# A change to a kernel

A Trainium2 kernel in Tile. Each change is traced through the code before it is run; then its result is given, and at the end why.

## The inputs

From the reference program:

~~~python
D_MODEL = 1024
BATCH = 1
SEQ = 256
DEPTH = 1
FOX_HEADS = 8
FOX_HEAD_DIM = 64
FOX_WIDTH = FOX_HEADS * FOX_HEAD_DIM
RET_HEADS = 4
RET_HEAD_DIM = 128
RET_WIDTH = RET_HEADS * RET_HEAD_DIM
MIX_WIDTH = FOX_WIDTH + RET_WIDTH
D_FF = 4 * D_MODEL
Q_BLOCK = 128
RET_CHUNK = 128
ROPE_BASE = 10000.0
EPS = 1e-6
N_MOD = 6
IN_COLS = 4 * FOX_WIDTH + FOX_HEADS + 4 * RET_WIDTH
DEPTH_2 = 2
NSA_HEADS = 8
NSA_KV_GROUPS = 2
NSA_HPG = NSA_HEADS // NSA_KV_GROUPS
NSA_HEAD_DIM = 64
NSA_WIDTH = NSA_HEADS * NSA_HEAD_DIM
NSA_KV_WIDTH = NSA_KV_GROUPS * NSA_HEAD_DIM
NSA_N_KV = 6
CMP_BLOCK = 32
CMP_STRIDE = 16
SEL_BLOCK = 64
SEL_TOP_N = 16
WINDOW = 512
NSA_QBLOCK = 64
POOL_WINDOWS = (2, 4, 8, 16)
POOL_GROUPS = len(POOL_WINDOWS)
POOL_WIDTH = D_MODEL - NSA_WIDTH
POOL_GROUP_DIM = POOL_WIDTH // POOL_GROUPS
A_IN = NSA_WIDTH + NSA_N_KV * NSA_KV_WIDTH + 3 * NSA_HEADS + POOL_WIDTH
GLA_HEADS = 4
GLA_KEY_WIDTH = D_MODEL // 2
GLA_VAL_WIDTH = D_MODEL
GLA_GATE_RANK = 16
def setup_inputs(seed=0):
    out = dict(first_inputs(seed))
    for name, value in second_inputs(seed + 1).items():
        if name != "x":
            out[name + "_2"] = value
    return out
def setup_inputs(seed=0):
    import zlib
    import numpy as np
    out = dict(_drawn_inputs(seed))
    spreads = {}
    factors = {'q_norm_gain': 8.0,
     'k_norm_gain': 8.0,
     'fox_out_gain': 8.0,
     'ret_out_gain': 7.239,
     'a_cmp_pos_2': 7.672,
     'a_cmp_b1_2': 54.69,
     'c_gate_b_2': 5.543}
    for name, (base, spread) in spreads.items():
        noise = np.random.default_rng([zlib.crc32(name.encode()), seed]).standard_normal(out[name].shape)
        drawn = base * np.exp(spread * noise) if base else spread * noise
        out[name] = __import__('jax').numpy.asarray(drawn.astype(out[name].dtype))
    for name, factor in factors.items():
        out[name] = (out[name] * factor).astype(out[name].dtype)
    return out
~~~

## The kernel

This version passes the check below.

~~~python
import math
from contextlib import ExitStack
import numpy as np
import concourse.bass as bass
import concourse.tile as tile
from concourse import mybir
from concourse._compat import with_exitstack
F32 = mybir.dt.float32
F32R = mybir.dt.float32r
BF16 = mybir.dt.bfloat16
U8 = mybir.dt.uint8
AF = mybir.ActivationFunctionType
ALU = mybir.AluOpType
AX = mybir.AxisListType
PSUM = bass.MemoryType.PSUM
P = 128
D = 1024
KT = 8
ALPHA = 4 ** 0.25
EPS = 1e-6
LN_EPS = 1e-5
NEG = -1e30
UNIT = 1088
C_ID, C_TRI, C_ONE, C_BTRI, C_SUF, C_MASK, C_GLA = (128 * i for i in range(7))
C_CMPA = 896
C_CMPM = C_CMPA + 32
C_END = C_CMPM + 32
V_C = 0
V_BADA = V_C + 8
V_GMIX = V_BADA + 48
V_GQ = V_GMIX + 8
V_GK = V_GQ + 1
V_BF = V_GK + 1
V_LN = V_BF + 8
V_PSC = V_LN + 64
V_NG = V_PSC + 4
V_POS = V_NG + 8
V_B1 = V_POS + 32
V_END = V_B1 + 2
@with_exitstack
def net(ctx: ExitStack, tc: tile.TileContext, a: dict, out: bass.AP):
    nc = tc.nc
    nc.scalar.preload_act_table_set("natural_log_exp_and_others")
    one = ctx.enter_context(tc.tile_pool(name="one", bufs=1))
    wp = ctx.enter_context(tc.tile_pool(name="wp", bufs=1))
    sp = ctx.enter_context(tc.tile_pool(name="sp", bufs=1))
    ps = ctx.enter_context(tc.tile_pool(name="ps", bufs=1, space=PSUM))
    uid = [0]
    def nm(s):
        uid[0] += 1
        return f"{s}_{uid[0]}"
    def b4(dt=F32, s="b4"):
        return sp.tile([P, 1056], dt, tag="b4", bufs=10, name=nm(s))[:, :1024]
    def b2(dt=F32, s="b2"):
        return sp.tile([P, 512], dt, tag="b2", bufs=14, name=nm(s))
    def aug():
        return sp.tile([P, 1056], F32, tag="b4", bufs=10, name=nm("aug")).rearrange("p (j h n) -> p j h n", j=2, h=8)
    def sm(n, s="sm", dt=F32, p=P):
        return sp.tile([P, n], dt, tag="sm%d" % (32 if n <= 32 else 128), bufs=24 if n <= 32 else 5, name=nm(s))[:p]
    def xt(s="x"):
        return sp.tile([P, 1024], F32, tag="x", bufs=2, name=nm(s))
    def actT(s):
        return sp.tile([P, KT, 256], F32R, tag="actT", bufs=4, name=nm(s))
    def bankA(s="pa"):
        return ps.tile([P, 512], F32, tag="A", bufs=4, name=nm(s))
    def bankL(s="pl"):
        return ps.tile([P, 512], F32, tag="L", bufs=2, name=nm(s))
    def bankT(s="pt"):
        return ps.tile([P, 512], F32, tag="T", bufs=2, name=nm(s))
    V, S, G, T = nc.vector, nc.scalar, nc.gpsimd, nc.tensor
    def tt(o, x, y, op, e=None):
        (e or V).tensor_tensor(o, x, y, op=op)
    def mm(o, l, r, start, stop):
        T.matmul(o, l, r, start=start, stop=stop)
    def mm3(o, lhs, rhs, start, stop):
        (lh, ll), (rh, rl) = lhs, rhs
        mm(o, lh, rl, start, False)
        mm(o, ll, rh, False, False)
        mm(o, lh, rh, False, stop)
    cst = one.tile([P, C_END], F32, name="cst")
    vec = one.tile([P, V_END], F32, name="vec")
    xs = [xt("x0"), xt("x1")]
    nc.sync.dma_start(vec, a["vec"])
    for t in range(2):
        nc.sync.dma_start(xs[t], a["x"][t * P:(t + 1) * P, :])
    nc.sync.dma_start(cst, a["cst"])
    ident = cst[:, C_ID:C_ID + P]
    tri = cst[:, C_TRI:C_TRI + P]
    ones = cst[:, C_ONE:C_ONE + P]
    identb = one.tile([P, P], BF16, name="identb")
    maskb = one.tile([P, P], BF16, name="maskb")
    glam = one.tile([P, P], U8, name="glam")
    G.tensor_copy(identb, ident)
    G.tensor_copy(maskb, cst[:, C_MASK:C_MASK + P])
    G.tensor_copy(glam, cst[:, C_GLA:C_GLA + P])
    def load(src, n, ada=False):
        raw = wp.tile([P, 1024 if ada else UNIT], F32, tag="rada" if ada else "raw", bufs=2 if ada else 3, name=nm("raw"))
        nc.sync.dma_start(raw[:, :n], src)
        return raw[:, :n]
    def unit(src, n, e=None, wide=False):
        if wide:
            raw = b4(s="wraw")[:, :n]
            nc.sync.dma_start(raw, src)
        else:
            raw = load(src, n)
        hi = wp.tile([P, UNIT], F32R, tag="wh", bufs=7, name=nm("wh"))[:, :n]
        lo = wp.tile([P, UNIT], F32R, tag="wl", bufs=7, name=nm("wl"))[:, :n]
        S.copy(hi, raw)
        tt(lo, raw, hi.bitcast(F32), ALU.subtract, e)
        return hi, lo
    def rstd(v, n):
        y = sm(n, "rs")
        w = sm(n, "rw")
        S.activation(w, v, AF.Ln)
        S.activation(y, w, AF.Exp, scale=-0.5)
        if n == 1:
            V.tensor_scalar(w, y, y, v, op0=ALU.mult, op1=ALU.mult)
        else:
            tt(w, y, y, ALU.mult)
            tt(w, w, v, ALU.mult)
        V.tensor_scalar(w, w, -0.5, 1.5, op0=ALU.mult, op1=ALU.add)
        r = sm(n, "rr")
        tt(r, y, w, ALU.mult)
        return r
    def bc(v, n):
        return v.unsqueeze(2).to_broadcast([v.shape[0], v.shape[1], n])
    def g3(x, k):
        return x.rearrange("p (k n) -> p k n", k=k)
    def transposes(src, n=4):
        pt = bankT()
        for i in range(n):
            T.transpose(pt[:, i * P:(i + 1) * P], src[:, i * P:(i + 1) * P], ident)
        return pt
    def split_T(src, t, hi, lo, g=None, b=None, k0=0, nk=8):
        for h in range(nk // 4):
            pt = g3(transposes(src[:, h * 512:(h + 1) * 512]), 4)
            ks = slice(k0 + 4 * h, k0 + 4 * h + 4)
            ho, lo_ = hi[:, ks, t * P:(t + 1) * P], lo[:, ks, t * P:(t + 1) * P]
            if g is None:
                S.copy(ho, pt)
                tt(lo_, pt, ho.bitcast(F32), ALU.subtract)
                continue
            h32 = g3(b2(s="h32"), 4)
            tt(h32, pt, bc(g[:, ks], P), ALU.mult)
            if b is not None:
                tt(h32, h32, bc(b[:, ks], P), ALU.add)
            S.copy(ho, h32)
            tt(lo_, h32, ho.bitcast(F32), ALU.subtract)
    def pair(hi, lo, k, t):
        return hi[:, k, t * P:(t + 1) * P], lo[:, k, t * P:(t + 1) * P]
    class Units:
        def __init__(self, src, idx, ncol, nk):
            self.src, self.idx, self.ncol, self.nk, self.got = src, idx, ncol, nk, {}
        def get(self, k):
            u = k // self.nk
            if u not in self.got:
                hi, lo = unit(self.src[self.idx + u, :, :self.nk * self.ncol], self.nk * self.ncol)
                self.got[u] = (g3(hi, self.nk), g3(lo, self.nk))
            hi, lo = self.got[u]
            return hi[:, k % self.nk], lo[:, k % self.nk]
    def proj_ts(h, us, t, bank=bankA):
        acc = bank("pj")
        for k in range(KT):
            mm3(acc[:, :us.ncol], pair(*h, k, t), us.get(k), k == 0, k == KT - 1)
        return acc
    def proj_ws(h, src, idx, bank=bankA):
        acc = bank("pw")
        for j in range(2):
            hi, lo = unit(src[idx + j, :, :1024], 1024)
            hi, lo = g3(hi, KT), g3(lo, KT)
            o = acc[:, j * 256:(j + 1) * 256]
            for k in range(KT):
                mm(o, hi[:, k], h[1][:, k], k == 0, False)
                mm(o, lo[:, k], h[0][:, k], False, False)
                mm(o, hi[:, k], h[0][:, k], False, k == KT - 1)
        return g3(acc, 2)
    cs = one.tile([P, 8], F32, name="cs")
    e8 = sm(8)
    S.activation(e8, vec[:, V_C:V_C + 8], AF.Exp, scale=-1.0)
    V.tensor_scalar(e8, e8, 1.0, None, op0=ALU.add)
    r8 = sm(8)
    V.reciprocal(r8, e8)
    tt(cs, vec[:, V_C:V_C + 8], r8, ALU.mult)
    modb = one.tile([P, 32], F32, name="modb")
    for i, j in enumerate((0, 1, 3, 4)):
        V.tensor_scalar(modb[:, i * 8:(i + 1) * 8], vec[:, V_BADA + j * 8:V_BADA + j * 8 + 8],
                        1.0 if j in (1, 4) else 0.0, None, op0=ALU.add)
    modc = one.tile([P, 32], F32, name="modc")
    def rms_scale(x, t):
        junk = b4(s="sq")
        ss = sm(1)
        S.activation(junk, x, AF.Square, accum_out=ss)
        v = sm(1)
        V.tensor_scalar(v, ss, 1.0 / D, EPS, op0=ALU.mult, op1=ALU.add)
        return rstd(v, 1)
    xnT = [b4(s="xnT") for _ in range(2)]
    for t in range(2):
        r = rms_scale(xs[t], t)
        xn = b4(s="xn")
        S.activation(xn, xs[t], AF.Identity, scale=r)
        for h in range(2):
            pt = transposes(xn[:, h * 512:(h + 1) * 512])
            S.copy(xnT[t][:, h * 512:(h + 1) * 512], pt)
    hA = (actT("hAh"), actT("hAl"))
    ffw = one.tile([P, 64], F32, name="ffw")
    nc.sync.dma_start(ffw, a["w_ff"])
    accs = {}
    ffp = bankT("ffp")
    h32s = {}
    def modulate(kb):
        raws = [b4(s="rada") for _ in range(2)]
        for i in range(2):
            nc.sync.dma_start(raws[i], a["w_ada_m"][kb, i])
        accA = sm(256, "ada")
        for k in range(KT):
            w = g3(raws[k // 4], 4)[:, k % 4]
            if k == 0:
                V.tensor_scalar(accA, w, cs[:, 0:1], None, op0=ALU.mult)
            else:
                V.scalar_tensor_tensor(accA, w, cs[:, k:k + 1], accA, op0=ALU.mult, op1=ALU.add)
        pm = bankT("pm")
        for j in range(2):
            mm(pm[:, j:j + 1], accA[:, j * P:(j + 1) * P], ones[:, 0:1], True, True)
        for j in range(2):
            tt(modc[:, j * 8 + kb:j * 8 + kb + 1], pm[:, j:j + 1], modb[:, j * 8 + kb:j * 8 + kb + 1], ALU.add)
        h32 = h32s[kb] = sm(256, "h32")
        for t in range(2):
            S.activation(h32[:, t * P:(t + 1) * P], xnT[t][:, kb * P:(kb + 1) * P], AF.Identity,
                         scale=modc[:, 8 + kb:9 + kb], bias=modc[:, kb:kb + 1])
        S.copy(hA[0][:, kb], h32)
        tt(hA[1][:, kb], h32, hA[0][:, kb].bitcast(F32), ALU.subtract)
    def project(kb):
        wa = unit(a["w_in_a"][kb, :, :1024], 1024, G, True)
        wb = unit(a["w_in_a"][kb, :, 1024:1536], 512, G)
        cols = [(w[0][:, c * 512:(c + 1) * 512], w[1][:, c * 512:(c + 1) * 512])
                for w, n in ((wa, 2), (wb, 1)) for c in range(n)]
        for t in range(2):
            for c in range(3):
                if kb == 0:
                    accs[t, c] = bankA("acc") if c < 2 else bankL("acc")
                mm3(accs[t, c], pair(*hA, kb, t), cols[c], kb == 0, kb == KT - 1)
        mm(ffp[0:8, 0:256], ffw[:, kb * 8:kb * 8 + 8], h32s.pop(kb), kb == 0, kb == KT - 1)
    modulate(0)
    for kb in range(KT):
        if kb + 1 < KT:
            modulate(kb + 1)
        project(kb)
    def ada_vec(i, e):
        acc = b4(s="ada")
        for k in range(KT):
            raw = load(a["w_ada_r"][i, k], 1024, True)
            c = cs[:, k:k + 1]
            if k == 0:
                e.tensor_scalar(acc, raw, c, None, op0=ALU.mult)
            elif e is V:
                e.scalar_tensor_tensor(acc, raw, c, acc, op0=ALU.mult, op1=ALU.add)
            else:
                e.tensor_scalar(raw, raw, c, None, op0=ALU.mult)
                tt(acc, acc, raw, ALU.add, e)
        return acc
    def gate_bc(i, j, e):
        acc = ada_vec(i, e)
        for h in range(2):
            row = b2(s="row")[0:1]
            nc.sync.dma_start(row, a["b_gate"][j:j + 1, h * 512:(h + 1) * 512])
            tt(acc[0:1, h * 512:(h + 1) * 512], acc[0:1, h * 512:(h + 1) * 512], row, ALU.add)
        g = b4(s="gate")
        for h in range(2):
            pt = bankT("pg")
            mm(pt, ones, acc[:, h * 512:(h + 1) * 512], True, True)
            S.copy(g[:, h * 512:(h + 1) * 512], pt)
        return g
    def mod_cols(i, j, e):
        acc = ada_vec(i, e)
        pt = bankT("pm")
        for k in range(KT):
            mm(pt[:, k:k + 1], acc[:, k * P:(k + 1) * P], ones[:, 0:1], True, True)
        tt(modc[:, j * 8:j * 8 + 8], pt[:, :8], modb[:, j * 8:j * 8 + 8], ALU.add)
    gq = one.tile([P, 1], F32, name="gq")
    V.tensor_scalar(gq[0:64], vec[0:64, V_GQ:V_GQ + 1], 0.125, None, op0=ALU.mult)
    V.tensor_scalar(gq[64:66], vec[64:66, V_GQ:V_GQ + 1], 1.0, None, op0=ALU.mult)
    logf, fqT, fkT, fv = {}, {}, {}, {}
    def fox_in(t):
        fft = sm(P, "fft", p=8)
        V.tensor_copy(fft, ffp[0:8, t * P:(t + 1) * P])
        res = aug()
        for j in range(2):
            G.memset(res[:, j, :, 64 + j], 1.0)
            S.copy(res[:, j, :, 0:64], g3(accs[t, j], 8))
        fv[t] = b2(s="fv")
        V.tensor_copy(fv[t], accs[t, 2])
        pc = bankT("cum")
        T.transpose(pc[:, 8:16], fft, ident[0:8, 0:8])
        z = sm(8)
        tt(z, pc[:, 8:16], vec[:, V_BF:V_BF + 8], ALU.add)
        w = sm(8)
        S.activation(w, z, AF.Abs)
        S.activation(w, w, AF.Exp, scale=-1.0)
        S.activation(w, w, AF.Ln, bias=1.0)
        lf = one.tile([P, 8], F32, name=f"logf{t}")
        V.scalar_tensor_tensor(lf, z, 0.0, w, op0=ALU.min, op1=ALU.subtract)
        logf[t] = lf
        ss = sm(16)
        for j in range(2):
            sq = b2(s="sq")
            S.activation(g3(sq, 8), res[:, j, :, 0:64], AF.Square)
            V.tensor_reduce(ss[:, j * 8:j * 8 + 8], g3(sq, 8), axis=AX.X, op=ALU.add)
        v = sm(16)
        V.tensor_scalar(v, ss, 1.0 / 64, EPS, op0=ALU.mult, op1=ALU.add)
        r = rstd(v, 16)
        pc = bankT("cum")
        mm(pc[:, :8], tri, lf, True, t == 0)
        if t == 1:
            mm(pc[:, :8], ones, logf[0], False, True)
        for j in range(2):
            x = res[:, j]
            if j == 0:
                V.tensor_copy(x[:, :, 65], pc[:, :8])
            else:
                V.tensor_scalar(x[:, :, 64], pc[:, :8], -1.0, None, op0=ALU.mult)
            tt(x[:, :, 0:64], x[:, :, 0:64], bc(r[:, j * 8:j * 8 + 8], 64), ALU.mult)
        for j, (d, g) in enumerate(((fqT, gq), (fkT, vec[:, V_GK:V_GK + 1]))):
            d[t] = b4(s="fT")
            for h in range(2):
                pt = bankT("fpt")
                for i in range(4):
                    T.transpose(pt[0:66, i * P:(i + 1) * P], res[:, j, 4 * h + i, :], ident)
                S.activation(d[t][0:66, h * 512:(h + 1) * 512], pt[0:66, :], AF.Identity, scale=g[0:66])
    mixed = (actT("mxh"), actT("mxl"))
    gmix = vec[:, V_GMIX:V_GMIX + 8]
    def sigmoid(src, s):
        o = b2(s=s)
        S.activation(o, src, AF.Exp, scale=-1.0)
        S.activation(o, o, AF.Ln, bias=1.0)
        S.activation(o, o, AF.Exp, scale=-1.0)
        return o
    def fox_core(t):
        nk = t + 1
        hb = 4 // nk
        rs = sm(8)
        o = bankA("fo")
        for b in range(8 // hb):
            lg = bankL("lg")
            lg4 = lg.rearrange("p (h k n) -> p h k n", h=hb, k=nk)
            for i in range(hb):
                h = b * hb + i
                for k in range(nk):
                    mm(lg4[:, i, k], fqT[t][0:66, h * P:(h + 1) * P], fkT[k][0:66, h * P:(h + 1) * P], i + k == 0, False)
            mm(lg4[:, :, t], identb, maskb[:, None, :].to_broadcast([P, hb, P]), False, True)
            nmx = sm(4)
            V.tensor_reduce(nmx[:, :hb], g3(lg, hb), axis=AX.X, op=ALU.max, negate=True)
            p = b2(s="p")
            for i in range(hb):
                h = b * hb + i
                S.activation(g3(p, hb)[:, i], g3(lg, hb)[:, i], AF.Exp, bias=nmx[:, i:i + 1],
                             accum_out=rs[:, h:h + 1])
            pt = transposes(p)
            pT = b2(s="pT")
            V.tensor_copy(pT, pt)
            for i in range(hb):
                h = b * hb + i
                for k in range(nk):
                    j = i * nk + k
                    mm(o[:, h * 64:(h + 1) * 64], pT[:, j * P:(j + 1) * P], fv[k][:, h * 64:(h + 1) * 64],
                       k == 0, k == t)
        ri = sm(8)
        V.reciprocal(ri, rs)
        sq = b2(s="sq")
        S.activation(sq, o, AF.Square)
        ss = sm(8)
        V.tensor_reduce(ss, g3(sq, 8), axis=AX.X, op=ALU.add)
        tt(ss, ss, ri, ALU.mult)
        tt(ss, ss, ri, ALU.mult)
        V.tensor_scalar(ss, ss, 1.0 / 64, EPS, op0=ALU.mult, op1=ALU.add)
        r = rstd(ss, 8)
        tt(r, r, ri, ALU.mult)
        fo = b2(s="fo")
        tt(g3(fo, 8), g3(o, 8), bc(r, 64), ALU.mult)
        return fo
    def fox_out(t, fo, fog):
        tt(fo, fo, sigmoid(fog, "sf"), ALU.mult)
        split_T(fo, t, *mixed, g=gmix, k0=0, nk=4)
    rope = b2(s="rope")
    nc.sync.dma_start(rope, a["rope"])
    dec = b4(s="dec")
    nc.sync.dma_start(dec, a["dec"])
    rT, rv = {}, {}
    def ret_rope(t, j, acc):
        cosf = rope[:, t * 256:t * 256 + P][:, None, :].to_broadcast([P, 4, P])
        sinf = rope[:, t * 256 + P:t * 256 + 2 * P]
        x = g3(acc, 4)
        o, w = b2(s="rp"), b2(s="rw")
        tt(g3(o, 4), x, cosf, ALU.mult)
        for h in range(2):
            d, s_ = slice(h * 64, h * 64 + 64), slice(64 - h * 64, 128 - h * 64)
            tt(g3(w, 4)[:, :, d], x[:, :, s_], sinf[:, d][:, None, :].to_broadcast([P, 4, 64]), ALU.mult)
        tt(o, o, w, ALU.add, G)
        pt = transposes(o)
        rT[t, j] = b2(s="rT")
        S.copy(rT[t, j], pt)
    def ret_core(t):
        sts = []
        for m in range(t + 1):
            st = bankL("st")
            for h in range(4):
                hs = slice(h * P, (h + 1) * P)
                mm(st[:, hs], rT[m, 1][:, hs], rT[t, 0][:, hs], True, True)
            sb = b2(s="st")
            tt(g3(sb, 4), g3(st, 4), g3(dec, 4)[:, :, (t - m) * P:(t - m + 1) * P], ALU.mult)
            sts.append(sb)
        o = bankA("ro")
        for h in range(4):
            hs = slice(h * P, (h + 1) * P)
            for m in range(t + 1):
                mm(o[:, hs], sts[m][:, hs], rv[m][:, hs], m == 0, m == t)
        return head_rms(o, 4, 1.0 / P, EPS)
    def head_rms(o, nh, inv, eps):
        sq = b2(s="sq")
        S.activation(sq, o, AF.Square)
        ss = sm(nh)
        V.tensor_reduce(ss, g3(sq, nh), axis=AX.X, op=ALU.add)
        V.tensor_scalar(ss, ss, inv, eps, op0=ALU.mult, op1=ALU.add)
        r = rstd(ss, nh)
        ro = b2(s="ro")
        tt(g3(ro, nh), g3(o, nh), bc(r, 512 // nh), ALU.mult)
        return ro
    def ret_out(t, ro, rg):
        s = sigmoid(rg, "sr")
        tt(s, s, rg, ALU.mult)
        tt(ro, ro, s, ALU.mult)
        split_T(ro, t, *mixed, g=gmix, k0=4, nk=4)
    for t in range(2):
        fox_in(t)
    grp = [Units(a["w_in_b"], 4 * i, 512, 2) for i in range(5)]
    fo, ro = {}, {}
    for t in range(2):
        fo[t] = fox_core(t)
    for j in range(2):
        for t in range(2):
            ret_rope(t, j, proj_ts(hA, grp[j], t))
    for t in range(2):
        acc = proj_ts(hA, grp[2], t)
        rv[t] = b2(s="rv")
        S.copy(rv[t], acc)
    gm = gate_bc(0, 0, V)
    for t in range(2):
        ro[t] = ret_core(t)
    mod_cols(1, 2, V)
    mod_cols(2, 3, V)
    for t in range(2):
        fox_out(t, fo[t], proj_ts(hA, grp[3], t))
    for t in range(2):
        ret_out(t, ro[t], proj_ts(hA, grp[4], t))
    def out_part(src, m, ks):
        us = [unit(src[k], 1024) for k in ks]
        for t in range(2):
            acc = [bankA("wo") for _ in range(2)]
            for (hi, lo), k in zip(us, ks):
                for c in range(2):
                    cs_ = slice(c * 512, (c + 1) * 512)
                    mm3(acc[c], pair(*m, k, t), (hi[:, cs_], lo[:, cs_]), k == ks[0], k == ks[-1])
            yield t, acc
    def mlp(w1a, w1b, w2, h, done):
        NTS = 2
        LATE = 3
        uT = {}
        def relu2(src):
            r = b2(s="relu")
            S.activation(r, src, AF.Relu)
            u = b2(s="sq")
            tt(u, r, r, ALU.mult, G)
            return u
        for t in range(2):
            for p in range(NTS):
                if t == 0:
                    uT[p] = (b2(F32R, "uh"), b2(F32R, "ul"))
                    uT[p, "w"] = Units(w1a, 2 * p, 256, 4)
                acc = proj_ts(h, uT[p, "w"], t, bankL)
                r = sm(256, "ur")
                S.activation(r, acc[:, :256], AF.Relu)
                tt(r, r, r, ALU.mult, G)
                pt = g3(transposes(r, 2)[:, :256], 2)
                ho, lo = (g3(x, 2)[:, :, t * P:(t + 1) * P] for x in uT[p])
                S.copy(ho, pt)
                tt(lo, pt, ho.bitcast(F32), ALU.subtract)
        def m1(p):
            acc = proj_ws(h, w1b, 2 * (p - NTS), bankL)
            u = relu2(acc.rearrange("p a n -> p (a n)"))
            uT[p] = (b2(F32R, "uh"), b2(F32R, "ul"))
            S.copy(uT[p][0], u)
            tt(uT[p][1], u, uT[p][0].bitcast(F32), ALU.subtract)
        ws = {}
        acc = {}
        def m2(p, t):
            for j in range(2):
                f = 2 * p + j
                if f not in ws:
                    ws[f] = unit(w2[f], 1024)
                hi, lo = ws[f]
                sl = slice(j * 256 + t * P, j * 256 + (t + 1) * P)
                for c in range(2):
                    if (t, c) not in acc:
                        acc[t, c] = bankA("m2")
                    cs_ = slice(c * 512, (c + 1) * 512)
                    mm3(acc[t, c], (uT[p][0][:, sl], uT[p][1][:, sl]), (hi[:, cs_], lo[:, cs_]), f == 0, f == 31)
        for p in range(16):
            if p + 2 < 16 and p + 2 >= NTS:
                m1(p + 2)
            if p < 16 - LATE:
                for t in range(2):
                    m2(p, t)
        for t in range(2):
            for p in range(16 - LATE, 16):
                m2(p, t)
            done(t, (acc[t, 0], acc[t, 1]))
    hB = (actT("hBh"), actT("hBl"))
    def add_gated(dst, x, banks, g):
        for c in range(2):
            cs_ = slice(c * 512, (c + 1) * 512)
            w = b2(s="ga")
            tt(w, banks[c], g[:, cs_], ALU.mult)
            tt(dst[:, cs_], w, x[:, cs_], ALU.add)
    for t, acc in out_part(a["w_out"], mixed, (0, 1, 2, 3)):
        add_gated(xs[t], xs[t], acc, gm)
    for t, acc in out_part(a["w_out"], mixed, (4, 5, 6, 7)):
        add_gated(xs[t], xs[t], acc, gm)
        r = rms_scale(xs[t], t)
        xn = b4(s="xn")
        V.tensor_scalar(xn, xs[t], r, None, op0=ALU.mult)
        split_T(xn, t, *hB, g=modc[:, 24:32], b=modc[:, 16:24])
    gf = gate_bc(3, 1, G)
    hC = (actT("hCh"), actT("hCl"))
    def done1(t, banks):
        add_gated(xs[t], xs[t], banks, gf)
        split_T(xs[t], t, *hC)
    mlp(a["m1a"], a["m1b"], a["m1o"], hB, done1)
    def lnv(i):
        return vec[:, V_LN + i * 8:V_LN + i * 8 + 8]
    def ln_bc(i):
        r = []
        for j in range(2):
            x = b4(s="lnb")
            nc.sync.dma_start(x, a["ln_nat"][i + j].unsqueeze(0).to_broadcast([P, 1024]))
            r.append(x)
        return r
    def add_res(y, x, banks, alpha):
        for c in range(2):
            cs_ = slice(c * 512, (c + 1) * 512)
            V.scalar_tensor_tensor(y[:, cs_], x[:, cs_], alpha, banks[c], op0=ALU.mult, op1=ALU.add)
    def layer_norm(banks, x, alpha=ALPHA):
        y = b4(s="y")
        st = sm(12)
        add_res(y, x, banks, alpha)
        for c in range(2):
            cs_ = slice(c * 512, (c + 1) * 512)
            V.bn_stats(st[:, c * 6:c * 6 + 6], y[:, cs_])
        mv = sm(2)
        V.bn_aggr(mv, g3(st, 2))
        v = sm(1)
        V.tensor_scalar(v, mv[:, 1:2], LN_EPS, None, op0=ALU.add)
        r = rstd(v, 1)
        V.tensor_scalar(y, y, mv[:, 0:1], r, op0=ALU.subtract, op1=ALU.mult)
        return y
    def ln_step(t, banks, x, i, nat, h, x_new, alpha=ALPHA):
        z = layer_norm(banks, x, alpha)
        split_T(z, t, *h, g=lnv(i), b=lnv(i + 1))
        tt(x_new, z, nat[0], ALU.mult, G)
        tt(x_new, x_new, nat[1], ALU.add, G)
    nsu = [Units(a["a_in_ts"], 2 * i, n, 4) for i, n in ((0, 256), (1, 268), (2, 268))]
    mixB = (actT("nmh"), actT("nml"))
    vkv = [b2(s="vkv")[:, :256] for _ in range(2)]
    un = [b2(s="un") for _ in range(2)]
    gat = [one.tile([P, 24], F32, name=f"gat{t}") for t in range(2)]
    def nsa_v(t):
        S.copy(vkv[t], proj_ts(hC, nsu[0], t)[:, :256])
    def nsa_u0(t):
        acc = proj_ts(hC, nsu[1], t)
        S.activation(gat[t], acc[:, :24], AF.Exp, scale=-1.0)
        V.tensor_scalar(gat[t], gat[t], 1.0, None, op0=ALU.add)
        V.reciprocal(gat[t], gat[t])
        V.tensor_copy(un[t][:, 0:244], acc[:, 24:268])
    def nsa_u1(t):
        V.tensor_copy(un[t][:, 244:512], proj_ts(hC, nsu[2], t)[:, :268])
    for t in range(2):
        nsa_v(t)
        nsa_u0(t)
    cmpw = [b4(s="cw1") for _ in range(2)]
    for j in range(2):
        nc.sync.dma_start(cmpw[j], a["cmp_w1"][j])
    cw2 = one.tile([64, P], F32, name="cw2")
    nc.sync.dma_start(cw2, a["cmp_w2"])
    acc = proj_ws(hC, a["a_in_ws"], 0)
    stk = b4(s="stk").rearrange("p (k g n) -> p k g n", k=2, g=2)
    for g in range(2):
        src = acc[64 * g:64 * g + 64]
        S.copy(stk[0:64, :, g, :], src)
        V.tensor_copy(stk[64:128, :, g, 0:255], src[:, :, 1:256])
    acc = proj_ws(hC, a["a_in_ws"], 2)
    kTg = [b2(s="kTg") for _ in range(2)]
    for g in range(2):
        (S.copy if g == 0 else V.tensor_copy)(kTg[g][0:64], acc[64 * g:64 * g + 64].rearrange("p a n -> p (a n)"))
    qTn = [b4(s="qTn") for _ in range(2)]
    for b in range(2):
        acc = proj_ws(hC, a["a_in_ws"], 4 + 2 * b)
        for t in range(2):
            for par in range(2):
                src = acc[64 * par:64 * par + 64, :, t * P:(t + 1) * P]
                dst = qTn[t][0:64].rearrange("p (h n) -> p h n", h=8)[:, 4 * b + par:4 * b + par + 3:2]
                if par == 0:
                    S.activation(dst, src, AF.Identity, scale=0.125)
                else:
                    V.tensor_scalar(dst, src, 0.125, None, op0=ALU.mult)
    blk = b4(s="blk")[:, :960].rearrange("p (k l g i) -> p k l g i", k=2, l=16, g=2)
    for j in range(2):
        for g in range(2):
            s0 = stk[:, j, g, :]
            src = bass.AP(s0.tensor, s0.offset, [s0.ap[0], [2, 16], [16, 15]])
            tt(blk[:, j, :, g, :], src, bc(vec[:, V_POS + 16 * j:V_POS + 16 * j + 16], 15), ALU.add)
    ph = bankT("ph")
    for j in range(2):
        for l in range(16):
            mm(ph[0:64, j * 30:j * 30 + 30], cmpw[j][:, l * 64:(l + 1) * 64],
               blk[:, j, l].rearrange("p g i -> p (g i)"), l == 0, l == 15)
    hx, hw = sm(60, p=64), sm(60, p=64)
    for j in range(2):
        V.tensor_scalar(hx[:, j * 30:j * 30 + 30], ph[0:64, j * 30:j * 30 + 30],
                        vec[0:64, V_B1 + j:V_B1 + j + 1], None, op0=ALU.add)
    tt(hw, hx, hx, ALU.mult)
    V.tensor_scalar(hw, hw, 0.044715, 1.0, op0=ALU.mult, op1=ALU.add)
    tt(hw, hw, hx, ALU.mult)
    S.activation(hw, hw, AF.Exp, scale=-2.0 * math.sqrt(2.0 / math.pi))
    V.tensor_scalar(hw, hw, 1.0, None, op0=ALU.add)
    hr = sm(60, p=64)
    V.reciprocal(hr, hw)
    tt(hx, hx, hr, ALU.mult)
    pk = bankT("pk")
    mm(pk[0:64, 0:30], cw2[:, 0:64], hx[:, 0:30], True, True)
    for g in range(2):
        mm(pk[0:15, 64 + 64 * g:128 + 64 * g], hx[:, 30 + 15 * g:45 + 15 * g], cw2[:, 64:128], True, True)
    kcT = sm(30, "kcT", p=64)
    V.tensor_copy(kcT, pk[0:64, 0:30])
    vcm = one.tile([15, P], F32, name="vcm")
    V.tensor_copy(vcm, pk[0:15, 64:192])
    def nsa_core(t):
        nk = t + 1
        gv = gat[t].rearrange("p (h b) -> p h b", b=3)
        sc = bankT("sc")
        sc3 = sc[:, 0:120].rearrange("p (h c) -> p h c", h=8)
        for h in range(8):
            mm(sc3[:, h], qTn[t][0:64, h * P:(h + 1) * P], kcT[:, 15 * (h // 4):15 * (h // 4) + 15], True, True)
        w = sm(120)
        w3 = w.rearrange("p (h c) -> p h c", h=8)
        tt(w3, sc3, cst[:, C_CMPA + 16 * t:C_CMPA + 16 * t + 15][:, None, :].to_broadcast([P, 8, 15]), ALU.add)
        mx = sm(8)
        V.tensor_reduce(mx, w3, axis=AX.X, op=ALU.max)
        tt(w3, w3, bc(mx, 15), ALU.subtract)
        S.activation(w, w, AF.Exp)
        tt(w3, w3, cst[:, C_CMPM + 16 * t:C_CMPM + 16 * t + 15][:, None, :].to_broadcast([P, 8, 15]), ALU.mult)
        fc = sm(8)
        V.tensor_reduce(fc, w3, axis=AX.X, op=ALU.add)
        V.tensor_scalar(fc, fc, 1e-30, None, op0=ALU.max)
        V.reciprocal(fc, fc)
        tt(fc, fc, gv[:, :, 0], ALU.mult)
        tt(w3, w3, bc(fc, 15), ALU.mult)
        pcT = b4(s="pcT")
        for b in range(2):
            pt = bankT("pct")
            for i in range(4):
                T.transpose(pt[0:15, i * P:(i + 1) * P], w3[:, 4 * b + i, :], ident)
            S.copy(pcT[0:15, b * 512:(b + 1) * 512], pt[0:15, :])
        for g in range(2):
            o = bankA("no")
            oP = [o[64 * par:64 * par + 64, 0:256].rearrange("p (a n) -> p a n", a=2) for par in range(2)]
            for par in range(2):
                rhs = g3(pcT[0:15, g * 512:(g + 1) * 512], 4)[:, par:par + 3:2]
                mm(oP[par], vcm[:, g * 64:g * 64 + 64], rhs, True, False)
            pTs = [[b2(s="npT") for _ in range(nk)] for _ in range(2)]
            for i in range(0, 4, 2 // nk):
                hs = list(range(i, i + 2 // nk))
                lg = bankL("nl")
                lg5 = lg.rearrange("p (h b k n) -> p h b k n", h=len(hs), b=2, k=nk)
                for n, hh in enumerate(hs):
                    h = 4 * g + hh
                    rhs = g3(kTg[g][0:64], 2)[:, :, 0:nk * P]
                    mm(lg5[:, n].rearrange("p b k n -> p b (k n)"), qTn[t][0:64, h * P:(h + 1) * P], rhs, n == 0, False)
                md = lg5[:, :, :, t].rearrange("p h b n -> p (h b) n")
                mm(md, identb, maskb[:, None, :].to_broadcast([P, 2 * len(hs), P]), False, True)
                nm_ = sm(4)
                nb = 2 * len(hs)
                V.tensor_reduce(nm_[:, :nb], g3(lg, nb), axis=AX.X, op=ALU.max, negate=True)
                p = b2(s="np")
                rs = sm(4)
                for q in range(nb):
                    S.activation(g3(p, nb)[:, q], g3(lg, nb)[:, q], AF.Exp, bias=nm_[:, q:q + 1],
                                 accum_out=rs[:, q:q + 1])
                f = sm(4)
                V.reciprocal(f[:, :nb], rs[:, :nb])
                h0 = 4 * g + i
                tt(f[:, :nb].rearrange("p (h b) -> p h b", b=2), f[:, :nb].rearrange("p (h b) -> p h b", b=2),
                   gv[:, h0:h0 + len(hs), 1:3], ALU.mult)
                tt(g3(p, nb), g3(p, nb), bc(f[:, :nb], 512 // nb), ALU.mult)
                pt = transposes(p).rearrange("p (h b k n) -> p h b k n", h=len(hs), b=2, k=nk)
                for n, hh in enumerate(hs):
                    for br in range(2):
                        for k in range(nk):
                            pass
                for br in range(2):
                    for k in range(nk):
                        dst = g3(pTs[br][k], 4)[:, i:i + len(hs)]
                        (S.copy if (br + k) % 2 else V.tensor_copy)(dst, pt[:, :, br, k])
            for br in range(2):
                for k in range(nk):
                    for par in range(2):
                        rhs = g3(pTs[br][k], 4)[:, par:par + 3:2]
                        mm(oP[par], vkv[k][:, br * P + g * 64:br * P + g * 64 + 64], rhs, False, br == 1 and k == t)
            ho, lo = (m[:, 2 * g:2 * g + 2, t * P:(t + 1) * P] for m in mixB)
            src = g3(o[:, 0:256], 2)
            S.copy(ho, src)
            tt(lo, src, ho.bitcast(F32), ALU.subtract)
    for t in range(2):
        nsa_core(t)
    for t in range(2):
        nsa_u1(t)
    poA, poB = b4(s="poA"), b2(s="poB")
    nc.sync.dma_start(poA, a["poolc"][:, 0:1024])
    nc.sync.dma_start(poB, a["poolc"][:, 1024:1536])
    pw = b2(s="pw")
    nc.sync.dma_start(pw, a["pool_w"])
    for g in range(4):
        gs = slice(g * P, (g + 1) * P)
        pr = bankA("pr")
        mm(pr[:, 0:P], un[0][:, gs], poA[:, g * 256:g * 256 + P], True, True)
        mm(pr[:, P:256], un[0][:, gs], poA[:, g * 256 + P:g * 256 + 256], True, False)
        mm(pr[:, P:256], un[1][:, gs], poB[:, gs], False, True)
        rT_ = sm(256, "prT")
        V.tensor_copy(rT_, pr[:, :256])
        py = bankA("py")
        mm(py[:, :256], pw[:, gs], rT_, True, True)
        sc_ = vec[:, V_PSC + g:V_PSC + g + 1]
        S.activation(mixB[0][:, 4 + g], py[:, :256], AF.Identity, scale=sc_)
        V.scalar_tensor_tensor(mixB[1][:, 4 + g], py[:, :256], sc_, mixB[0][:, 4 + g].bitcast(F32),
                               op0=ALU.mult, op1=ALU.subtract)
    hD = (actT("hDh"), actT("hDl"))
    for t, acc in out_part(a["a_out"], mixB, (4, 5, 6, 7)):
        add_res(xs[t], xs[t], acc, ALPHA)
    nat = ln_bc(0)
    for t, acc in out_part(a["a_out"], mixB, (0, 1, 2, 3)):
        ln_step(t, acc, xs[t], 0, nat, hD, xs[t], 1.0)
    hE = (actT("hEh"), actT("hEl"))
    nat2 = ln_bc(2)
    mlp(a["m2a"], a["m2b"], a["m2o"], hD, lambda t, b: ln_step(t, b, xs[t], 2, nat2, hE, xs[t]))
    gw2 = b2(s="gw2")
    nc.sync.dma_start(gw2[0:17], a["gla_w2"])
    mixC = (actT("gmh"), actT("gml"))
    gv_u = [Units(a["c_in_v0"], 0, 272, 4), Units(a["c_in_v1"], 0, 512, 2), Units(a["c_in_v2"], 0, 256, 4)]
    vt = [b4(s="vt") for _ in range(2)]
    loga, E, Ei, kuE, bl = {}, {}, {}, {}, {}
    def gla_a(t):
        acc = proj_ts(hE, gv_u[0], t)
        av = sm(16)
        V.tensor_copy(av, acc[:, 0:16])
        S.copy(vt[t][:, 0:256], acc[:, 16:272])
        pt = bankT("pa")
        T.transpose(pt[0:16, 0:P], av, ident)
        aT = sm(P, "aT", p=17)
        G.memset(aT, 1.0)
        V.tensor_copy(aT[0:16], pt[0:16, 0:P])
        z = bankA("gz")
        mm(z, aT, gw2[0:17], True, True)
        w = b2(s="gw")
        S.activation(w, z, AF.Abs)
        S.activation(w, w, AF.Exp, scale=-1.0)
        S.activation(w, w, AF.Ln, bias=1.0)
        V.scalar_tensor_tensor(w, z, 0.0, w, op0=ALU.min, op1=ALU.subtract)
        loga[t] = w
        pb = bankA("gb")
        for h in range(4):
            hs = slice(h * P, (h + 1) * P)
            mm(pb[:, hs], w[:, hs], cst[:, C_BTRI:C_BTRI + P], True, True)
        E[t], Ei[t] = b2(s="E"), b2(s="Ei")
        S.activation(E[t], pb, AF.Exp)
        S.activation(Ei[t], pb, AF.Exp, scale=-1.0)
        bl_ = sm(4)
        V.tensor_copy(bl_, g3(pb, 4)[:, :, 63])
        kuE[t] = sm(256, "kuE")
        for h in range(4):
            S.activation(kuE[t][:, h * 64:h * 64 + 64], pb[:, h * P:h * P + 64], AF.Exp, scale=-1.0,
                         bias=bl_[:, h:h + 1])
    def gla_v(t, i):
        c0, n = ((256, 512), (768, 256))[i - 1]
        acc = proj_ts(hE, gv_u[i], t)
        (S.copy if i == 1 else V.tensor_copy)(vt[t][:, c0:c0 + n], acc[:, :n])
    gla_a(0)
    gla_v(0, 1)
    gla_a(1)
    gla_v(1, 1)
    for t in range(2):
        gla_v(t, 2)
    ktT = [b2(s="ktT") for _ in range(2)]
    kuT = [sm(256, "kuT") for _ in range(2)]
    qtT = [b2(s="qtT") for _ in range(2)]
    kT0 = b2(s="kT0")
    for b in range(2):
        acc = proj_ws(hE, a["c_in_k"], 2 * b)
        for t in range(2):
            src = acc[:, :, t * P:(t + 1) * P]
            hs = slice(2 * b, 2 * b + 2)
            tt(g3(ktT[t], 4)[:, hs], src, g3(Ei[t], 4)[:, hs], ALU.mult)
            tt(g3(kuT[t], 4)[:, hs], src[:, :, 0:64], g3(kuE[t], 4)[:, hs], ALU.mult)
        S.copy(g3(kT0, 4)[:, 2 * b:2 * b + 2], acc[:, :, 0:P])
    sf = bankA("sf")
    mm(sf, cst[:, C_SUF:C_SUF + P], loga[0], True, True)
    sfe = b2(s="sfe")
    S.activation(sfe, sf, AF.Exp)
    ks = b2(s="ks")
    tt(ks, transposes(kT0), sfe, ALU.mult)
    state = b4(s="state")
    for b in range(2):
        pst = bankA("pst")
        for i in range(2):
            h = 2 * b + i
            mm(pst[:, i * 256:(i + 1) * 256], ks[:, h * P:(h + 1) * P], vt[0][:, h * 256:(h + 1) * 256], True, True)
        S.copy(state[:, b * 512:(b + 1) * 512], pst)
    for b in range(2):
        acc = proj_ws(hE, a["c_in_q"], 2 * b)
        for t in range(2):
            hs = slice(2 * b, 2 * b + 2)
            V.scalar_tensor_tensor(g3(qtT[t], 4)[:, hs], acc[:, :, t * P:(t + 1) * P], P ** -0.5, g3(E[t], 4)[:, hs],
                                   op0=ALU.mult, op1=ALU.mult)
    go = {}
    def gla_core(t):
        pa = bankL("att")
        po = bankT("off")
        for h in range(4):
            hs = slice(h * P, (h + 1) * P)
            mm(pa[:, hs], ktT[t][:, hs], qtT[t][:, hs], True, True)
            mm(po[0:64, h * 64:h * 64 + 64], kuT[t][:, h * 64:h * 64 + 64], qtT[t][:, h * P + 64:(h + 1) * P],
               True, True)
        at = b2(s="at")
        G.memset(at, 0.0)
        V.copy_predicated(g3(at, 4), glam[:, None, :].to_broadcast([P, 4, P]), g3(pa, 4))
        S.copy(g3(at[0:64], 4)[:, :, 64:128], g3(po[0:64, 0:256], 4))
        if t == 1:
            qx = b2(s="qx")
            G.tensor_copy(g3(qx, 4)[:, :, 0:64], g3(qtT[1], 4)[:, :, 0:64])
            tt(g3(qx, 4)[:, :, 64:128], g3(qtT[1], 4)[:, :, 64:128],
               g3(E[1], 4)[:, :, 63:64].to_broadcast([P, 4, 64]), ALU.mult)
        res = []
        for b in range(2):
            o = bankA("go")
            for i in range(2):
                h = 2 * b + i
                os_ = slice(i * 256, (i + 1) * 256)
                mm(o[:, os_], at[:, h * P:(h + 1) * P], vt[t][:, h * 256:(h + 1) * 256], True, t == 0)
                if t == 1:
                    mm(o[:, os_], qx[:, h * P:(h + 1) * P], state[:, h * 256:(h + 1) * 256], False, True)
            res.append(head_rms(o, 2, 1.0 / 256, LN_EPS))
        return res
    for t in range(2):
        go[t] = gla_core(t)
    ru = [Units(a["c_in_r"], 4 * i, 512, 2) for i in range(2)]
    for b in range(2):
        for t in range(2):
            acc = proj_ts(hE, ru[b], t)
            s = sigmoid(acc, "gs")
            tt(s, s, acc, ALU.mult)
            tt(s, s, go[t][b], ALU.mult)
            split_T(s, t, *mixC, g=vec[:, V_NG:V_NG + 8], k0=4 * b, nk=4)
    hF = (actT("hFh"), actT("hFl"))
    for t, acc in out_part(a["c_out"], mixC, (0, 1, 2, 3)):
        add_res(xs[t], xs[t], acc, ALPHA)
    nat = ln_bc(4)
    for t, acc in out_part(a["c_out"], mixC, (4, 5, 6, 7)):
        ln_step(t, acc, xs[t], 4, nat, hF, xs[t], 1.0)
    natF = ln_bc(6)
    def final(t, banks):
        z = layer_norm(banks, xs[t])
        for c in range(2):
            cs_ = slice(c * 512, (c + 1) * 512)
            tt(z[:, cs_], z[:, cs_], natF[0][:, cs_], ALU.mult)
            tt(z[:, cs_], z[:, cs_], natF[1][:, cs_], ALU.add)
            nc.sync.dma_start(out[t * P:(t + 1) * P, cs_], z[:, cs_])
    mlp(a["m3a"], a["m3b"], a["m3o"], hF, final)
def _constants():
    f = np.float32
    j = np.arange(P)
    c = np.zeros((P, C_END), f)
    c[:, C_ID:C_ID + P] = np.eye(P)
    c[:, C_TRI:C_TRI + P] = j[:, None] <= j[None, :]
    c[:, C_ONE:C_ONE + P] = 1.0
    same = (j[:, None] // 64) == (j[None, :] // 64)
    c[:, C_BTRI:C_BTRI + P] = ((j[:, None] <= j[None, :]) & same) / 16.0
    c[:, C_SUF:C_SUF + P] = (j[:, None] > j[None, :]) / 16.0
    c[:, C_MASK:C_MASK + P] = np.where(j[:, None] >= j[None, :], 0.0, NEG)
    c[:, C_GLA:C_GLA + P] = (j[:, None] <= j[None, :]) & same
    end = np.arange(15) * 16 + 31
    for t in range(2):
        ok = end[None, :] <= (t * P + j)[:, None]
        c[:, C_CMPA + 16 * t:C_CMPA + 16 * t + 15] = np.where(ok, 0.0, NEG)
        c[:, C_CMPM + 16 * t:C_CMPM + 16 * t + 15] = ok
    inv = (10000.0 ** (-np.arange(0, P, 2, dtype=f) / f(P))).astype(f)
    ang = (np.arange(256, dtype=f)[:, None] * inv[None, :]).astype(f)
    cos, sin = np.cos(ang).astype(f), np.sin(ang).astype(f)
    rope = np.concatenate([cos, cos, -sin, sin], 1).reshape(2, P, 256).transpose(1, 0, 2).reshape(P, 512)
    lg = np.log(1.0 - 2.0 ** (-5.0 - np.arange(4)))
    diff = (np.arange(256)[None, :] - j[:, None]).astype(np.float64)
    dec = np.where(diff[:, None, :] >= 0, np.exp(np.maximum(diff, 0)[:, None, :] * lg[None, :, None]), 0.0) * P ** -0.5
    A = np.zeros((4, 256, 256))
    for g, w in enumerate((2, 4, 8, 16)):
        for t in range(256):
            A[g, t, max(0, t - w + 1):t + 1] = 1.0 / min(t + 1, w)
            A[g, t, t] -= 1.0
    AT = A.transpose(2, 0, 1)
    pool = np.concatenate([AT[:P].reshape(P, 1024), AT[P:, :, P:].reshape(P, 512)], 1)
    return c, rope.astype(f), dec.reshape(P, 1024).astype(f), pool.astype(f)
def _arrays(i):
    f = np.float32
    A = np.ascontiguousarray
    i = {k: np.asarray(v) for k, v in i.items()}
    c, rope, dec, pool = _constants()
    def cols(v, n):
        return v.reshape(n, P).T
    def ts(w, nk):
        n = w.shape[1]
        return w.reshape(KT // nk, nk, P, n).transpose(0, 2, 1, 3).reshape(KT // nk, P, nk * n)
    def ws(w):
        n = w.shape[1] // P
        return w.reshape(KT, P, n, P).transpose(2, 1, 0, 3).reshape(n, P, 1024)
    def pad(us):
        m = max(u.shape[2] for u in us)
        return np.concatenate([np.pad(u, ((0, 0), (0, 0), (0, m - u.shape[2]))) for u in us], 0)
    v = np.zeros((P, V_END), f)
    v[:, V_C:V_C + 8] = cols(i["c"][0], 8)
    v[:, V_BADA:V_BADA + 48] = cols(i["b_ada"][0], 48)
    v[:, V_GMIX:V_GMIX + 4] = cols(i["fox_out_gain"][0].reshape(-1), 4)
    v[:, V_GMIX + 4:V_GMIX + 8] = cols(i["ret_out_gain"][0].reshape(-1), 4)
    v[:, V_GQ:V_GQ + 2] = 1.0
    v[0:64, V_GQ] = i["q_norm_gain"][0]
    v[0:64, V_GK] = i["k_norm_gain"][0]
    v[:, V_BF:V_BF + 8] = i["b_forget"][0][None]
    lns = [i[n][l] for l in range(2) for n in ("ln1_g_2", "ln1_b_2", "ln2_g_2", "ln2_b_2")]
    for n, x in enumerate(lns):
        v[:, V_LN + 8 * n:V_LN + 8 * n + 8] = cols(x, 8)
    v[:, V_PSC:V_PSC + 4] = cols(i["a_pool_scale_2"][0], 4)
    v[:, V_NG:V_NG + 8] = np.tile(cols(i["c_norm_g_2"][0], 2), (1, 4))
    v[:, V_POS:V_POS + 32] = i["a_cmp_pos_2"][0].reshape(2, 16, P).transpose(2, 0, 1).reshape(P, 32)
    v[0:64, V_B1:V_B1 + 2] = i["a_cmp_b1_2"][0].T
    wa = i["w_ada"][0]
    m = wa[:, :2048].reshape(2, 4, P, 2, KT, P).transpose(4, 0, 2, 1, 3, 5).reshape(KT, 2, P, 1024)
    rest = wa.reshape(KT, P, 6, 1024)[:, :, (2, 3, 4, 5)].transpose(2, 0, 1, 3)
    wi = i["w_in"][0]
    fq, fk, fv, fog = (wi[:, 512 * n:512 * n + 512] for n in range(4))
    ff = wi[:, 2048:2056]
    rq, rk, rv, rg = (wi[:, 2056 + 512 * n:2056 + 512 * n + 512] for n in range(4))
    aw = i["a_w_in_2"][0]
    kv = aw[:, 512:1280].reshape(1024, 6, P)
    gu = aw[:, 1280:]
    cw = i["c_w_in_2"][0]
    r = {
        "x": i["x"][0], "vec": v, "cst": c, "rope": rope, "dec": dec, "poolc": pool,
        "w_ada_m": m, "w_ada_r": rest,
        "b_gate": i["b_ada"][0].reshape(6, 1024)[[2, 5]],
        "w_in_a": np.concatenate([fq, fk, fv], 1).reshape(KT, P, 1536),
        "w_ff": ff.reshape(KT, P, 8).transpose(1, 0, 2).reshape(P, 64),
        "w_in_b": np.concatenate([ts(w, 2) for w in (rq, rk, rv, fog, rg)], 0),
        "w_out": i["w_out"][0].reshape(KT, P, D),
        "ln_nat": np.stack(lns),
        "a_in_ts": pad([ts(np.concatenate([kv[:, 3], kv[:, 5]], 1), 4), ts(gu[:, :268], 4), ts(gu[:, 268:], 4)]),
        "a_in_ws": ws(np.concatenate([kv[:, 0], kv[:, 1], kv[:, 2], kv[:, 4], aw[:, :512]], 1)),
        "cmp_w1": i["a_cmp_w1_2"][0].reshape(2, 16, P, 64).transpose(0, 2, 1, 3).reshape(2, P, 1024),
        "cmp_w2": i["a_cmp_w2_2"][0].transpose(1, 0, 2).reshape(64, P),
        "pool_w": i["a_pool_w_2"][0].transpose(1, 0, 2).reshape(P, 512),
        "a_out": i["a_w_out_2"][0].reshape(KT, P, D),
        "gla_w2": np.concatenate([i["c_gate_w2_2"][0], i["c_gate_b_2"]], 0),
        "c_in_v0": ts(np.concatenate([cw[:, 3072:3088], cw[:, 1024:1280]], 1), 4),
        "c_in_v1": ts(cw[:, 1280:1792], 2),
        "c_in_v2": ts(cw[:, 1792:2048], 4),
        "c_in_k": ws(cw[:, 512:1024]), "c_in_q": ws(cw[:, 0:512]),
        "c_in_r": np.concatenate([ts(cw[:, 2048:2560], 2), ts(cw[:, 2560:3072], 2)], 0),
        "c_out": i["c_w_out_2"][0].reshape(KT, P, D),
    }
    for n, (w1, w2) in enumerate(((i["w_mlp_in"][0], i["w_mlp_out"][0]),
                                  (i["mlp_w1_2"][0], i["mlp_w2_2"][0]),
                                  (i["mlp_w1_2"][1], i["mlp_w2_2"][1]))):
        r[f"m{n + 1}a"] = np.concatenate([ts(w1[:, 256 * p:256 * p + 256], 4) for p in range(2)], 0)
        r[f"m{n + 1}b"] = ws(w1[:, 512:])
        r[f"m{n + 1}o"] = w2.reshape(32, P, D)
    return {k: A(x.astype(f, copy=False)) for k, x in r.items()}
def kernel(**inputs):
    import concourse.bacc as _bacc
    from concourse.bass_utils import run_bass_kernel_spmd as _run
    nc = _bacc.Bacc("TRN2", target_bir_lowering=False, num_devices=1)
    arrays, aps = {}, {}
    for name, x in _arrays(inputs).items():
        arrays[f"in_{name}_dram"] = x
        aps[name] = nc.dram_tensor(f"in_{name}_dram", x.shape, F32, kind="ExternalInput").ap()
    out = nc.dram_tensor("out_0_dram", (256, D), F32, kind="ExternalOutput").ap()
    with tile.TileContext(nc) as tc:
        net(tc, aps, out)
    r = _run(nc, [arrays], core_ids=[0])
    return r.results[0]["out_0_dram"].reshape(1, 256, D)
~~~

## The check

Each version is built for the chip and then run in the instruction-level simulator with its race detector on. The run must end, and the outputs must be finite and agree with the reference within bounds. A version can fail by a data race, a semaphore race, a deadlock, NaN or inf, wrong values, a read of memory that it has not written, or a refusal by the build. The simulator fills memory that was never written with NaN and refuses most reads of bytes that still belong to an earlier tile. Tile gives a tile its slot at its first write; tiles of one tag take their slots in the order in which the code first writes them, while other ready work may be reordered; a deadlock over slots is found when the kernel is built.

## Change 1, to the kernel above

~~~diff
--- before.py
+++ after.py
@@ -50,11 +50,11 @@
         uid[0] += 1
         return f"{s}_{uid[0]}"
     def b4(dt=F32, s="b4"):
-        return sp.tile([P, 1056], dt, tag="b4", bufs=10, name=nm(s))[:, :1024]
+        return sp.tile([P, 1056], dt, tag="b4", bufs=8, name=nm(s))[:, :1024]
     def b2(dt=F32, s="b2"):
-        return sp.tile([P, 512], dt, tag="b2", bufs=14, name=nm(s))
+        return sp.tile([P, 512], dt, tag="b2", bufs=10, name=nm(s))
     def aug():
-        return sp.tile([P, 1056], F32, tag="b4", bufs=10, name=nm("aug")).rearrange("p (j h n) -> p j h n", j=2, h=8)
+        return sp.tile([P, 1056], F32, tag="b4", bufs=8, name=nm("aug")).rearrange("p (j h n) -> p j h n", j=2, h=8)
     def sm(n, s="sm", dt=F32, p=P):
         return sp.tile([P, n], dt, tag="sm%d" % (32 if n <= 32 else 128), bufs=24 if n <= 32 else 5, name=nm(s))[:p]
     def xt(s="x"):
@@ -208,7 +208,7 @@
     ffp = bankT("ffp")
     h32s = {}
     def modulate(kb):
-        raws = [b4(s="rada") for _ in range(2)]
+        raws = [sp.tile([P, 1024], F32, tag="ra0", bufs=4, name=nm("rada")) for _ in range(2)]
         for i in range(2):
             nc.sync.dma_start(raws[i], a["w_ada_m"][kb, i])
         accA = sm(256, "ada")
~~~

### Trace

1. The hunks in order.
 - `b4`: tag "b4" goes from 10 to 8 slots of [128, 1056] F32 (4224 bytes per partition).
 - `b2`: tag "b2" goes from 14 to 10 slots of [128, 512] F32 (2048 bytes).
 - `aug`: the same "b4" tag, also 8.
 - `modulate`: `raws` leaves "b4" for a new tag "ra0", 4 slots of [128, 1024] F32 (4096 bytes).
 No PSUM tag or index expression changes.

2. Space. Freed: 2×4224 + 4×2048 = 16640 bytes per partition. Added: 4×4096 = 16384. The net is 256 bytes less, so a build that fitted still fits.

3. New tiles in `modulate`. Each is filled by `nc.sync.dma_start(raws[i], a["w_ada_m"][kb, i])`, a [128, 1024] source into a [128, 1024] tile. `g3(raws[k // 4], 4)[:, k % 4]` gives 256 columns, as before. Two tiles per kb with four slots allow one kb of prefetch, and their only readers are the `accA` instructions of the same kb. This closes.

4. Does "b4" with 8 slots hold its peak? After `fox_in(1)`, live are `dec`, the last `res`, and fqT/fkT for two t: 1 + 1 + 4 = 6. `gate_bc` adds an `acc` and a `g` after fT is done. In the compression section, `cmpw` ×2, `stk`, `qTn` ×2 and `blk` make 6. At the tail, `vt` ×2, `state`, `nat` ×2, `natF` ×2 and a `y` do not exceed 8 even if all were counted together. This closes.

5. "b2" with 10 slots, first block. During the last `ret_rope`: `rope`, fo ×2, three rT, `o`, `w`, plus the new rT make 9. Before `ret_core(0)`: fo ×2, rT ×4, rv ×2 make 8, and `sb` makes 9; `sq` is at most 10. In `ret_core(1)`: fo ×2, rT[0,1], rT[1,0], rT[1,1], rv ×2, ro[0] make 8, and two `sb` make exactly 10. `sq` comes after the `st` matmuls, the last readers of the rT tiles. It fits with nothing to spare.

6. "b2" in `mlp`. At p = 0, `m1(2)`: uT[0], uT[1], uT[2] as hi/lo pairs make 6, plus `r` and `u`, 8. At p = 13, uT[13..15] make 6 plus 2. In `done`, t = 0, the three late pairs stay and one or two of `ga` or `h32` join. At most 8, so this closes.

7. "b2" in `nsa_core`. Written beforehand: `vkv` ×2 (`nsa_v`), `un` ×2 (`V.tensor_copy(un[t][:, 0:244], ...)` in `nsa_u0`), and `kTg` ×2. That is 6. `un` stays live until the pooling matmuls, after `nsa_u1`. For t = 0, nk = 1: `pTs` holds 2 tiles and `p` one, 9 in all.

8. For t = 1, nk = 2, g = 0: `range(0, 4, 2 // nk)` runs i = 0, 1, 2, 3 with one head each. At i = 0, `p` takes slot 7. The transposes read it and release it. Then `dst = g3(pTs[br][k], 4)[:, i:i + len(hs)]` first-writes four tiles, (br, k) over 2×2: 6 + 4 = 10. All slots are taken. At i = 1, `p = b2(s="np")` is first written by the Exp and needs an eleventh.

9. Can any of the ten be released without that `p`?
 - `pTs`: columns of i = 1..3 are still to be written from transposes of later `p` tiles, and the `mm(oP[par], vkv[k]...)` readers follow the whole i loop. No.
 - `vkv`: read by those same matmuls. No.
 - `kTg[0]`: read by the lg matmuls of i = 1, 2, 3. Tag "L" has two banks, and the lg of i = 3 needs the lg of i = 1 evacuated by the Exp into the missing `p`. No.
 - `kTg[1]`: read in g = 1, whose lg tiles follow in the same tag order. No.
 - `un`: could the pooling run ahead? `nsa_u1` might, but pooling needs `poB` and `pw`, which are "b2" tiles first written after every `np` tile. For `un[0]` alone, the g = 3 read of `pr` comes after `py` tiles in tag "A" that need `pw`. No.
 The wait therefore closes on itself. With the former 14 slots the count of 11 fitted.

10. Remaining places. In the GLA section, extra "b2" pressure comes later in code order; it cannot be met before step 8. No unwritten read or illegal operand was introduced.

11. Weighing: space, the new tag and "b4" close. The "b2" count of 11 live tiles against 10 slots at t = 1, g = 0, i = 1 holds on every schedule, since same-tag first writes keep code order. The forecast is a slot deadlock found when the kernel is built.

Verdict before the run: it deadlocks (chance of passing: 3 in 100).

### Result

The version deadlocked.

~~~text
DeadlockException: Deadlock detected!
Tile nl_869_4350 (needed by I-4351, InstMatmult from kernel.py::74) is waiting for a slot of tag 'L' of pool 'ps' (bufs=2); all of that tag's slots are held by nl_857_4306, nl_863_4328.
Tile np_859_4311 (needed by I-4313, InstActivation from kernel.py::694) is waiting for a slot of tag 'b2' of pool 'sp' (bufs=10); all of that tag's slots are held by kTg_777_3899, kTg_778_3900, npT_847_4280, npT_848_4281, npT_849_4282, npT_850_4283, un_742_3628, un_743_3629, vkv_740_3626, vkv_741_3627.
Tile wh_957_4703 (needed by I-4705, InstTensorCopy from kernel.py::108) is waiting for a slot of tag 'wh' of pool 'wp' (bufs=7); all of that tag's slots are held by wh_930_4601, wh_933_4607, wh_936_4613, wh_939_4619, wh_948_4685, wh_951_4691, wh_954_4697.
Tile raw_1003_4897 (needed by I-4898, InstDMACopy from kernel.py::98) is waiting for a slot of tag 'raw' of pool 'wp' (bufs=3); all of that tag's slots are held by raw_956_4701, raw_992_4850, raw_995_4868.
If the tiles on a line above must be live at the same time, raise bufs= for their tag or give some of them another tag.
  line 998, in kernel: with tile.TileContext(nc) as tc:
~~~

## Trying a fix

Steps 7 to 9 found it: tag "b2" has 10 slots, and np_859 needs an eleventh beside vkv ×2, un ×2, kTg ×2 and npT ×4. The nl, wh and raw lines queue behind it. Moving `un` to "ra0", idle after `modulate(7)`, leaves nine live and costs no space.

~~~diff
--- before.py
+++ after.py
@@ -570,5 +570,5 @@
     mixB = (actT("nmh"), actT("nml"))
     vkv = [b2(s="vkv")[:, :256] for _ in range(2)]
-    un = [b2(s="un") for _ in range(2)]
+    un = [sp.tile([P, 512], F32, tag="ra0", bufs=4, name=nm("un")) for _ in range(2)]
     gat = [one.tile([P, 24], F32, name=f"gat{t}") for t in range(2)]
     def nsa_v(t):
~~~

At t = 1, "b2" then holds vkv ×2, kTg ×2, npT ×4 and one np: nine of ten. The two `un` tiles need 2048 of the 4096 bytes of an "ra0" slot, all of whose earlier tiles end with `accA`, so neither space nor a wait is added. The remaining risk is a place where "b2" or "b4" is tighter than counted: `ret_core(1)` reaches exactly ten "b2" tiles, and the GLA section stays at nine or below. Chance of passing: 93 in 100.

The patched version passed the check.

The run confirms that freeing two "b2" slots ends the deadlock; the patched version was not run on a chip. The patch cures the fault for the check and keeps the whole change. "`ret_core(1)` reaches exactly ten" is false: rT tiles are freed before each `sb`, so the two `sb` see 8 and 7 live tiles. Eleven "b2" slots would be another place to mend, at 2048 bytes more, untested.

## Why change 1 failed

The rule comes from the check's terms, by which one tag's first writes keep code order, and from Tile, where a slot frees only after its tile's last use. Tag "b2" therefore needs a slot for each tile held across the head loop, plus one for the next `p`. Before the change, 14 slots protected these same attention lines, whose peak is eleven.

On a chip. The build stops while the instructions are being ordered, so no program exists and nothing reaches a chip.

The trace in hindsight. Steps 8 and 9 decided it. Step 5 has false counts. In the last `ret_rope`, `w` and `o` have had their last reads (the add and the transposes) before the new rT is written, so "make 9" is false: the peak is `rope`, fo ×2, three rT, `o` and `w`, 8. "`sb` makes 9" in `ret_core(0)`: rT[0,0] has its last read in the st matmuls before `sb` is written, so 8. "two `sb` make exactly 10" in `ret_core(1)`: rT[0,1] is freed before the first `sb`, giving 7 + 1 = 8; rT[1,0] and rT[1,1] go before the second, leaving fo ×2, rv ×2, ro[0] and two `sb`, 7. "It fits with nothing to spare" therefore falls; the verdict did not rest on it. Step 6 also counts one too many: `r` is last read in making `u`, before uT[2] is written, so uT[0..2] and `u` make 7, and likewise at p = 13; its bound of 8 still holds. The GLA section of step 10 was first put to the check by the patched version, which passed with the same 10 "b2" and 8 "b4" slots.

To carry over. When a change lowers `bufs` of a shared tag, count the tiles of that tag that are still to be written or read where a new one is first written, those held across a loop included. Add the new one, and check whether any holder can be released without it.
